# State-space layer with gating, then three-branch attention, in split float32

A Trainium2 kernel in Tile, and a series of changes to it. Each change is traced through the code, then its result is given.

The projections' matrix products are mostly three matmuls each over operands split into a rounded high part and a remainder, so that they act as float32. `Weights` streams units of up to 128 x 1024 through three `wr` slots, splits each one, mostly into an `hl` slot, and hands it to the loop that multiplies it. `layer0_in` runs the input projections while `Background.tick` advances generators on several lanes, which emit the state-space work between the matmuls; `project_out` adds the residual and normalises, and `layer1_in` runs the attention. Tile pools give the buffers their slots and Tile makes the semaphores, so the emission order of writes and reads decides which data an instruction sees and which slot it must wait for.

## The inputs

The reference program's inputs, by name, type and shape:

~~~text
x: float32 [1, 512, 2048]
a_w_in: float32 [1, 2048, 2048]
a_lam_re: float32 [1, 64, 64]
a_lam_im: float32 [1, 64, 64]
a_log_dt: float32 [1, 64]
a_b_re: float32 [1, 64, 64, 16]
a_b_im: float32 [1, 64, 64, 16]
a_c_re: float32 [1, 64, 16, 64]
a_c_im: float32 [1, 64, 16, 64]
a_d: float32 [1, 1024]
a_w_glu: float32 [1, 1024, 1024]
a_b_glu: float32 [1, 1024]
a_w_out: float32 [1, 1024, 2048]
kv_w: float32 [2048, 3072]
cmp_pos_k: float32 [32, 128]
cmp_w1_k: float32 [4096, 128]
cmp_w2_k: float32 [128, 128]
cmp_pos_v: float32 [32, 128]
cmp_w1_v: float32 [4096, 128]
cmp_w2_v: float32 [128, 128]
b_w_in: float32 [1, 2048, 8240]
b_w_out: float32 [1, 2048, 2048]
ln_g: float32 [2, 2048]
ln_b: float32 [2, 2048]
~~~

## The kernel

This version passes the check below. Parts that the changes do not touch are left out, as marked.

~~~python
import math
from collections import deque
from contextlib import ExitStack
import numpy as np
import concourse.bass as bass
import concourse.tile as tile
from concourse import mybir
from concourse.masks import make_identity
F32 = mybir.dt.float32
F32R = mybir.dt.float32r
I32 = mybir.dt.int32
AF = mybir.ActivationFunctionType
OP = mybir.AluOpType
AX = mybir.AxisListType
PSUM = bass.MemoryType.PSUM
DRAM = bass.MemoryType.DRAM
T = 512
D = 2048
KD = D // 128
E = 1024
KE = E // 128
G = 64
GP = 8
L = 8
NCH = T // L
NH = 16
NKV = 4
ALPHA = 4.0 ** 0.25
LN_EPS = 1e-5
NEG = -1e30
MAGIC = 12582912.0
class Weights:
    RAW, HL = 3, 3
    def __init__(self, nc, pool, units):
        self.nc, self.pool, self.units = nc, pool, units
        self.extra, self.side, self.whole = {}, {}, set()
        self.pool_units = set()
        self.by_dma = set()
        self.raw, self.hl = {}, {}
        self.nd = self.ns = 0
    def _dma(self):
        i = self.nd
        ap = self.units[i]
        t = self.pool.tile([128, 1024], F32, tag="wr", name="wr", bufs=self.RAW)
# ... lines 45 to 48 left out
    def _split(self):
# ... lines 50 to 52 left out
        if i in self.side:
            pool, k = self.side[i]
            t = pool.tile([128, k, 2 * (n // k)], F32R, name="wside")
            h, l = t[:, :, :n // k], t[:, :, n // k:]
            r = r[:, :n].rearrange("p (k m) -> p k m", k=k)
            self.nc.scalar.copy(h, r)
            self.nc.vector.tensor_tensor(l, r, h.bitcast(F32), OP.subtract)
            self.hl[i] = t
            self.ns += 1
            return
        pool, tag, bufs = self.extra.get(i, (self.pool, "", self.HL))
        hl = pool.tile([128, 2, 1024], F32R, tag="hl" + tag, name="hl", bufs=bufs)
        h, l = hl[:, 0], hl[:, 1]
        self.nc.scalar.copy(h[:, :n], r[:, :n])
        if i in self.by_dma:
            self.nc.scalar.mul(l[:, :n], h[:, :n].bitcast(F32), -1.0)
            self.nc.gpsimd.dma_start(l[:, :n], self.units[i], accum_op=OP.add)
        else:
            eng = self.nc.gpsimd if i in self.pool_units else self.nc.vector
            eng.tensor_tensor(l[:, :n], r[:, :n], h[:, :n].bitcast(F32), OP.subtract)
        self.hl[i] = hl if i in self.whole else (h, l)
        self.ns += 1
    def ahead(self, i, loads=RAW - 1):
        i = min(i, len(self.units) - 1)
        while self.ns <= i:
            while self.nd <= min(self.ns + loads, len(self.units) - 1):
                self._dma()
            self._split()
        while self.nd <= min(self.ns + loads, len(self.units) - 1):
            self._dma()
    def get(self, i, ahead=2, loads=RAW - 1):
        self.ahead(i + ahead, loads)
        return self.hl.pop(i)
class Background:
    def __init__(self, lanes, in_turn=False):
        self.order = (lambda i: i) if in_turn else (lambda i: self.ready[i])
        self.lanes = [deque() for _ in range(lanes)]
        self.ready = [0] * lanes
        self.now = 0
    def add(self, lane, gen):
        self.lanes[lane].append(gen)
    def advance(self, lane):
        q, ended = self.lanes[lane], False
        while q:
            try:
                gap = next(q[0])
            except StopIteration:
                q.popleft()
                ended = True
                continue
            if gap is False:
                return ended
            self.ready[lane] = self.now + (GAP if gap is None else gap)
            return True
        return ended
    def step(self):
        for lane in sorted(range(len(self.lanes)), key=self.order):
            if self.advance(lane):
                return True
        return False
    def tick(self, n=3, most=1):
        self.now += n
        for lane in sorted(range(len(self.lanes)), key=self.order):
            if self.ready[lane] <= self.now and self.advance(lane):
                most -= 1
                if not most:
                    return
    def drain(self):
        while self.step():
            pass
        assert not any(self.lanes)
GAP = 18
REST = 21
GS = (12, 24, 24, 24, 24, 21, 24)
GC = (18, 18, 18)
GV = (24, 24, 24, 24, 24, 24)
LANES = (0, 2, 3, 1)
TICK = (3, 1)
def emit(tc, A, out):
    nc = tc.nc
    V, S, P, PE, SP = nc.vector, nc.scalar, nc.gpsimd, nc.tensor, nc.sync
    units, index = [], {}
    def add_units(name, ap, lo=0):
        for i in range(ap.shape[0]):
            index[name, i] = len(units)
            units.append(ap[i])
# ... lines 139 to 160 left out
    with ExitStack() as top:
        const = top.enter_context(tc.tile_pool(name="const", reuse_waits="tile", bufs=1))
        wp = top.enter_context(tc.tile_pool(name="wp", reuse_waits="tile", bufs=1))
        xp = top.enter_context(tc.tile_pool(name="xp", reuse_waits="tile", bufs=1))
        dram = top.enter_context(tc.tile_pool(name="dram", bufs=1, space=DRAM))
        W = Weights(nc, wp, units)
# ... lines 167 to 169 left out
        sz_d = dram.tile([KE, 128, T], F32, name="sz_d")
        x1_d = dram.tile([4, 128, D], F32, name="x1_d")
        y_d = dram.tile([NH, 128, T], F32, name="y_d")
        with ExitStack() as sc:
            yh, yl, yscope = layer0_in(c, sc, sz_d)
        with yscope, ExitStack() as sc:
            xh, xl = project_out(c, sc, index["w_out"], OUT0, KE, yh, yl, lambda k: None, A["x"], A["ln_g"][0],
                                 A["ln_b"][0], x1_d, True)
        with ExitStack() as sc:
            y = layer1_in(c, sc, seq, xh, xl, y_d)
        with ExitStack() as sc:
            y.pool = sc.enter_context(tc.tile_pool(name="yr", reuse_waits="tile", bufs=5, side="right"))
            project_out(c, sc, index["b_w_out"], OUT1, NH, y.h, y.l, y.prep, x1_d, A["ln_g"][1], A["ln_b"][1], out, False)
class Core:
    def __init__(self, tc, A, W, index, const, xp):
        self.tc, self.nc, self.A, self.W, self.index, self.xp = tc, tc.nc, A, W, index, xp
        self.ident = const.tile([128, 128], F32, name="ident")
        make_identity(self.nc, self.ident)
    def mm3(self, o, sh, sl, mh, ml, start, stop):
        PE = self.nc.tensor
        PE.matmul(o, sh, mh, start=start, stop=False)
        PE.matmul(o, sh, ml, start=False, stop=False)
        PE.matmul(o, sl, mh, start=False, stop=stop)
    def split(self, src, h, l):
        self.nc.scalar.copy(h, src)
        self.nc.vector.tensor_tensor(l, src, h.bitcast(F32), OP.subtract)
def horner(V, out, x, c):
    V.tensor_scalar(out, x, c[-1], None, OP.mult)
    for k in range(len(c) - 2, -1, -1):
        V.scalar_tensor_tensor(out, out, c[k], x, OP.add, OP.mult)
def exp_f32(V, x, n, r, p, ni, out):
    V.tensor_scalar(r, x, -87.0, 88.7, OP.max, OP.min)
    V.tensor_scalar(n, r, 1.4426950408889634, MAGIC, OP.mult, OP.add)
    V.tensor_scalar(n, n, -MAGIC, None, OP.add)
    V.scalar_tensor_tensor(r, n, -0.693359375, r, OP.mult, OP.add)
    V.scalar_tensor_tensor(r, n, 2.12194440e-4, r, OP.mult, OP.add)
    yield
    horner(V, p, r, [1.0 / math.factorial(k) for k in range(1, 9)])
    yield
    V.tensor_scalar(n, n, 127.0, 8388608.0, OP.add, OP.mult)
    V.tensor_copy(ni, n)
    V.scalar_tensor_tensor(p, p, 1.0, ni.bitcast(F32), OP.add, OP.mult)
    V.tensor_scalar(n, x, -87.0, None, OP.is_ge)
    V.tensor_tensor(out, p, n, OP.mult)
    yield
def pi_parts():
# ... lines 216 to 226 left out
    return parts
def sincos_f32(V, th, k, r, s, t, u, sin_o, cos_o):
    V.tensor_scalar(k, th, 1.0 / math.pi, MAGIC, OP.mult, OP.add)
    V.tensor_scalar(k, k, -MAGIC, None, OP.add)
    src = th
    for c in pi_parts():
        V.scalar_tensor_tensor(r, k, -c, src, OP.mult, OP.add)
        src = r
    yield
    V.tensor_scalar(t, k, 0.5, -0.25, OP.mult, OP.add)
    V.tensor_scalar(t, t, MAGIC, None, OP.add)
    V.tensor_scalar(t, t, -MAGIC, None, OP.add)
    V.scalar_tensor_tensor(t, t, -2.0, k, OP.mult, OP.add)
    V.tensor_scalar(t, t, -2.0, 1.0, OP.mult, OP.add)
    V.tensor_tensor(s, r, r, OP.mult)
    yield
    f = math.factorial
    horner(V, u, s, [(-1.0) ** k / f(2 * k + 1) for k in range(1, 8)])
    V.scalar_tensor_tensor(u, u, 1.0, r, OP.add, OP.mult)
    V.tensor_tensor(sin_o, u, t, OP.mult)
    yield
    horner(V, u, s, [(-1.0) ** k / f(2 * k) for k in range(1, 8)])
    V.scalar_tensor_tensor(cos_o, u, 1.0, t, OP.add, OP.mult)
    yield
def paced(gen, gap):
    for _ in gen:
        yield gap
PAD = 16 * (L - 1)
class S5:
    def __init__(self, c, sc, gT, bg):
        tc = c.tc
        self.bg, self.U = bg, {}
        self.u_d = c.dram.tile([8, GP, 16, L, NCH], F32, name="u_d")
        self.y_d = c.dram.tile([8, L, 16, GP, NCH], F32, name="ys_d")
        self.c, self.tc, self.nc, self.A, self.ident, self.gT = c, tc, tc.nc, c.A, c.ident, gT
        self.p1 = sc.enter_context(tc.tile_pool(name="s5p", reuse_waits="tile", bufs=1, side="right"))
        self.tb = sc.enter_context(tc.tile_pool(name="s5t", reuse_waits="tile", bufs=1, side="right"))
        self.ps = sc.enter_context(tc.tile_pool(name="s5ps", reuse_waits="tile", bufs=1, space=PSUM, side="right"))
        self.tab, self.raw, self.rot = {}, {}, {}
        self.summed = self.done = -1
        self.turned = False
        self.banks = False
        self.k_d = c.dram.tile([8, GP, 16, PAD + 128], F32, name="k_d")
        zero = self.tb.tile([64, PAD], F32, tag="ta", name="zero")
        self.nc.gpsimd.memset(zero, 0.0)
        self.nc.gpsimd.dma_start(self.k_d[:, :, :, :PAD].rearrange("t g c n -> (t g) c n"),
                                 zero.unsqueeze(1).to_broadcast([64, 16, PAD]))
    def load(self, ct):
        if ct >= 8 or ct in self.raw:
            return
        raw = self.tb.tile([128, 4, GP, 16], F32, tag="raw", name="raw", bufs=2)
        self.nc.gpsimd.dma_start(raw, self.A["bc"][ct])
        dk = self.tb.tile([16, GP, 16], F32, tag="dk", name="dk", bufs=2)
        self.nc.gpsimd.dma_start(dk, self.A["d"][ct].partition_broadcast(16))
        self.raw[ct] = raw, dk
    def params(self):
        nc, A, p1 = self.nc, self.A, self.p1
        V, S, P, SP = nc.vector, nc.scalar, nc.gpsimd, nc.sync
        scratch = self.tb.tile([128, 18, G], F32, tag="W1", name="scratch", bufs=2)
        pw = self.tb.tile([128, 17 * G], F32, tag="tb", name="pw")
        slot = iter(range(18))
        def new(nm):
            return scratch[:, next(slot)]
        lr, li, ld = new("lr"), new("li"), new("ld")
        for h in range(2):
            P.dma_start(lr[64 * h:64 * h + 64], A["lam_re"])
            P.dma_start(li[64 * h:64 * h + 64], A["lam_im"])
        P.dma_start(ld, A["log_dt"].partition_broadcast(128))
        sg = p1.tile([128, 1], F32, name="sg")
        V.memset(sg[0:64], 1.0)
        V.memset(sg[64:128], -1.0)
        self.sg = sg
        dt, x, mag, th = new("dt"), new("x"), new("mag"), new("th")
        a, b, c, d = new("ta"), new("tb"), new("tc"), new("td")
        e = new("te")
        ni = new("ni").bitcast(I32)
        yield
        yield from exp_f32(V, ld, a, b, c, ni, dt)
        V.tensor_tensor(x, lr, dt, OP.mult)
        V.tensor_tensor(th, li, dt, OP.mult)
        sn, cs = new("sn"), new("cs")
        yield from sincos_f32(V, th, a, b, c, d, e, sn, cs)
        self.load(0)
        self.bg.add(2, self.turns(cs, sn, e, ld, dt, new("tf"), th, new("tg"), new("th2")))
        yield from exp_f32(V, x, a, b, c, ni, mag)
        yield
        X = pw[:, 512:].rearrange("p (g n) -> p g n", n=9)
        Y = p1.tile([128, G, 9], F32, name="Y")
        Xs = p1.tile([128, G, 9], F32, name="Xs")
        V.memset(X[:, :, 0:1], 1.0)
        V.memset(Y[:, :, 0:1], 0.0)
        ar, ai = X[:, :, 1], Y[:, :, 1]
        V.tensor_tensor(ar, mag, cs, OP.mult)
        V.tensor_tensor(ai, mag, sn, OP.mult)
        yield
        V.tensor_tensor(a, lr, lr, OP.mult)
        V.tensor_tensor(b, li, li, OP.mult)
        V.tensor_tensor(a, a, b, OP.add)
        inv = x
        V.reciprocal(inv, a)
        am1 = d
        V.tensor_scalar(am1, ar, -1.0, None, OP.add)
        cr = p1.tile([128, G], F32, name="cr")
        sci = p1.tile([128, G], F32, name="sci")
        V.tensor_tensor(a, am1, lr, OP.mult)
        V.tensor_tensor(b, ai, li, OP.mult)
        V.tensor_tensor(a, a, b, OP.add)
        V.tensor_tensor(cr, a, inv, OP.mult)
# ... lines 335 to 361 left out
        m8 = p1.tile([128, G], F32, name="m8")
# ... lines 363 to 367 left out
    def turns(self, cs, sn, c, u0, u1, u2, u3, d, e):
        P, p1 = self.nc.gpsimd, self.p1
        RB = p1.tile([128, 2, G, 8], F32, name="RB")
        RA = p1.tile([128, 2, G, 4], F32, name="RA")
        self.RA, self.RB = RA, RB
        for R in (RA, RB):
            P.memset(R[:, 0, :, 0], 1.0)
            P.memset(R[:, 1, :, 0], 0.0)
        c0, s0 = cs, sn
        for j in range(1, 8):
            if j < 3:
                dc, ds_ = (u0, u1) if j == 1 else (u2, u3)
            else:
                R, at = (RB, 1 << (j - 3)) if j < 6 else (RA, 1 << (j - 6))
                dc, ds_ = R[:, 0, :, at], R[:, 1, :, at]
            P.tensor_tensor(c, c0, s0, OP.subtract)
            P.tensor_tensor(d, c0, s0, OP.add)
            P.tensor_tensor(e, c0, s0, OP.mult)
            P.tensor_tensor(dc, c, d, OP.mult)
            P.tensor_scalar(ds_, e, 2.0, None, OP.mult)
            c0, s0 = dc, ds_
            yield TPACE
            if j % 2 == 0:
                continue
            P.tensor_tensor(c, dc, dc, OP.mult)
            P.tensor_tensor(d, ds_, ds_, OP.mult)
            P.tensor_tensor(c, c, d, OP.add)
            P.tensor_scalar(c, c, -0.5, 1.5, OP.mult, OP.add)
            P.tensor_tensor(dc, dc, c, OP.mult)
            P.tensor_tensor(ds_, ds_, c, OP.mult)
            yield TPACE
        t = self.tb.tile([128, 2, G, 8], F32, tag="rt1", name="rtmp")
        def turn(Co, So, C, Sn, cn, sn_, t):
            P.tensor_tensor(t[:, 0], Sn, sn_, OP.mult)
            P.tensor_tensor(t[:, 1], C, sn_, OP.mult)
            P.tensor_tensor(Co, C, cn, OP.mult)
            P.tensor_tensor(Co, Co, t[:, 0], OP.subtract)
            P.tensor_tensor(So, Sn, cn, OP.mult)
            P.tensor_tensor(So, So, t[:, 1], OP.add)
        for R, n in ((RB, 2), (RB, 4), (RA, 2)):
            sh = [128, G, n - 1]
            turn(*(R[:, i, :, n + 1:2 * n] for i in range(2)), *(R[:, i, :, 1:n] for i in range(2)),
                 *(R[:, i, :, n:n + 1].to_broadcast(sh) for i in range(2)), t[:, :, :, :n - 1])
            yield TPACE
        turn(*(RB[:, i] for i in range(2)), *(RB[:, i] for i in range(2)),
             *(z.unsqueeze(2).to_broadcast([128, G, 8]) for z in (u2, u3)), t)
        yield TPACE
        for R in (RA, RB):
            P.tensor_scalar(R[:, 1], R[:, 1], self.sg, None, OP.mult)
        self.nsb = p1.tile([128, G, 8], F32, name="nsb")
        P.tensor_scalar(self.nsb, RB[:, 1], -1.0, None, OP.mult)
        self.turned = True
        yield 1
    def rotation(self, ct):
        V, S, tb = self.nc.vector, self.nc.scalar, self.tb
        gs = slice(ct * GP, ct * GP + GP)
        M = NCH // 2
        CS = tb.tile([128, 2, GP, NCH], F32, tag="CS", name="CS")
        t = tb.tile([128, 2, GP, M], F32, tag="rt1", name="rt1")
# ... lines 427 to 438 left out
    def tables(self, ct):
        nc, tb = self.nc, self.tb
        V, S, P, PE, SP = nc.vector, nc.scalar, nc.gpsimd, nc.tensor, nc.sync
        gs = slice(ct * GP, ct * GP + GP)
        t = {}
        def new(nm, shape, bufs=1, tag=None):
            t[nm] = tb.tile([128] + shape, F32, tag=tag or nm, name=nm, bufs=bufs)
            return t[nm]
# ... lines 447 to 464 left out
        kd = tb.tile([16, GP, 16], F32, tag="kd", name="kd")
# ... lines 466 to 483 left out
        kp = tb.tile([16, GP, L, 16], F32, tag="kp", name="kp")
        kps = self.ps.tile([16, GP * 128], F32, tag="y", name="kps")
# ... lines 486 to 503 left out
        for half in range(2):
            qps = self.ps.tile([128, 4, 128], F32, tag="tp", name="qps", bufs=2)
# ... lines 506 to 510 left out
    def bring(self, ct):
        SP = self.nc.sync
# ... lines 513 to 515 left out
        U = self.tb.tile([128, GP, NCH], F32, tag="U", name="U", bufs=2)
# ... lines 517 to 526 left out
    def apply(self, ct):
        nc, tb = self.nc, self.tb
        V, S, P, PE, SP = nc.vector, nc.scalar, nc.gpsimd, nc.tensor, nc.sync
        U, t = self.U.pop(ct), self.tab.pop(ct)
        C, Sn = self.rot.pop(ct)
        def turn(o, x, y, op):
            for i in (0, 64):
                V.tensor_tensor(o[i:i + 64], x[i:i + 64], y[64 - i:128 - i], op)
        s1 = self.ps.tile([128, GP, NCH], F32, tag="s1", name="s1", bufs=2)
# ... lines 536 to 539 left out
        e1 = tb.tile([128, GP, NCH], F32, tag="e1", name="e1")
        e2 = tb.tile([128, GP, NCH], F32, tag="e2", name="e2")
        H = tb.tile([128, GP, NCH], F32, tag="H", name="H")
        M8 = tb.tile([128, GP, NCH], F32, tag="M8", name="M8")
# ... lines 544 to 549 left out
        def fl(z):
            return z.rearrange("p g k -> p (g k)")
# ... lines 552 to 559 left out
        ys = self.ps.tile([128, GP, NCH], F32, tag="s1", name="yps", bufs=2)
# ... lines 561 to 566 left out
        gy = tb.tile([128, GP, NCH], F32, tag="H", name="gy")
# ... lines 568 to 571 left out
    def chain(self):
        yield from paced(self.params(), PACE)
        t, p, r = self.tables(0), self.tables(1), self.rotation(0)
        for what in START:
            if what == "r":
                while not self.turned:
                    yield False
                next(r)
            elif what == "b":
                while not self.banks:
                    yield False
            elif what in "tp":
                next({"t": t, "p": p}[what])
            yield SLOT
        for ct in range(8):
            while ct not in self.U:
                yield False
            a = self.apply(ct)
            r = self.rotation(ct + 1) if ct < 7 else iter(())
            t = p
            p = self.tables(ct + 2) if ct < 6 else iter(())
            for step in CYCLE.split():
                for what in step:
                    next({"a": a, "t": t, "p": p, "r": r}[what], None)
                yield SLOT
XL_DVE = (0, 1, 10, 11, 12, 13, 14, 15)
TPACE = 8
PACE = 9
DMA_FROM = 11
EARLY = 2
ESPLIT = -4
UA = 1
SLOT = 3
START = 'ttttttb....ttttt.rprppp'
CYCLE = 'a a t a t a tt t rt ar a t a p a p ap p'
L0_TILES = [('u', 4), ('z', 0), ('u', 5), ('z', 1), ('u', 6), ('z', 2), ('z', 3), ('u', 7), ('z', 4), ('z', 5), ('z', 6), ('z', 7)]
def layer0_in(c, sc, sz_d):
    tc, nc, A, W, index, mm3, split = c.tc, c.nc, c.A, c.W, c.index, c.mm3, c.split
    V, S, P, PE, SP = nc.vector, nc.scalar, nc.gpsimd, nc.tensor, nc.sync
    xh = c.xp.tile([128, KD, T], F32R, tag="xh", name="xh")
    xl = c.xp.tile([128, KD, T], F32R, tag="xl", name="xl")
    left = ExitStack()
    g_p = left.enter_context(tc.tile_pool(name="gp", reuse_waits="tile", bufs=1))
    gT = g_p.tile([128, KE, T], F32, name="gT")
    pj = left.enter_context(tc.tile_pool(name="pj", reuse_waits="tile", bufs=2, space=PSUM))
    right = ExitStack()
    st = right.enter_context(tc.tile_pool(name="st", reuse_waits="tile", bufs=1, side="right"))
    bg = Background(4)
    s5 = S5(c, right, gT, bg)
    def z_out(n, ps):
        z = st.tile([128, T], F32, tag="z", name="z", bufs=2)
        S.activation(z, ps, AF.Tanh, scale=0.5)
        yield 9
        V.scalar_tensor_tensor(z, z, 1.0, ps, OP.add, OP.mult)
        SP.dma_start(sz_d[n], z)
        yield 1
    def u_out(n, ps):
        S.copy(gT[:, n].rearrange("p (s k) -> p s k", s=L), ps.rearrange("p (k s) -> p s k", s=L)[:, ::-1])
    def u_back(n):
        S.dma_start(s5.u_d[n].rearrange("g c s k -> (g c) (s k)"), gT[:, n])
        bg.add(1, s5.bring(n))
    def by_time(a):
        return a.rearrange("p (s k) -> p k s", s=L)
    def split_g(k):
        split(by_time(gT[:, k]), *(z.rearrange("p (k s) -> p k s", s=L) for z in gs[k]))
    spare = ("z", "z", "U", "U", "e1", "e2", "H")
    xr = {}
    def load_x(k):
        if k < KD:
            i = k % len(spare)
            pool = st if i < 2 else s5.tb
            xr[k] = pool.tile([128, T], F32, tag=spare[i], name="xr", bufs=spare.count(spare[i]))
            SP.dma_start(xr[k], A["xT"][k])
    bg.add(0, s5.chain())
    pss = [pj.tile([128, T], F32, tag="ps", name="ps") for _ in range(2)]
    pss += [s5.ps.tile([128, T], F32, tag="tp", name="ps", bufs=2) for _ in range(2)]
    load_x(0)
    W.ahead(0, 0)
    for k in (1, 2):
        load_x(k)
    for u, ks in enumerate([(0,), (1,)] + [(k, k + 1) for k in range(2, KD, 2)]):
        h, l = W.get(u, 0, 1)
        for k in ks:
            load_x(k + 3)
            x = xr.pop(k)
            S.copy(xh[:, k], x)
            (V if k in XL_DVE else P).tensor_tensor(xl[:, k], x, xh[:, k].bitcast(F32), OP.subtract)
            if k == ks[-1]:
                W.ahead(u + 1)
            for n in range(4):
                lo = 512 * (k - ks[0]) + 128 * n
                ns = slice(lo, lo + 128)
                mm3(pss[n], h[:, ns], l[:, ns], xh[:, k], xl[:, k], k == 0, k == KD - 1)
                bg.tick()
    for n in range(4):
# ... lines 667 to 672 left out
    gs = [tuple(g_p.tile([128, T], F32R, tag=f"g{k}{z}", name="g") for z in "hl") for k in range(EARLY)]
    for what in L0_TILES:
# ... lines 675 to 677 left out
        ps = pj.tile([128, T], F32, tag="ps", name="ps")
        for u in range(2):
            h, l = W.get(index[what] + u, 1)
            for k in range(8):
                if k == 2:
                    W.ahead(index[what] + u + 2)
                kk = 8 * u + k
                ks = slice(k * 128, k * 128 + 128)
                mm3(ps, h[:, ks], l[:, ks], xh[:, kk], xl[:, kk], kk == 0, kk == 15)
                bg.tick(3, 2)
        n = what[1]
# ... lines 689 to 691 left out
        else:
            bg.add(3, z_out(n, ps))
            bg.advance(3)
    gh = c.xp.tile([128, KE, T], F32R, tag="xh", name="gh")
    gl = c.xp.tile([128, KE, T], F32R, tag="xl", name="gl")
    gs += [(gh[:, k], gl[:, k]) for k in range(EARLY, KE)]
    pss, hls = [], []
    for n in range(2):
        pss.append(pj.tile([128, T], F32, tag="ps", name="ps"))
        hls.append(W.get(index["w_glu", n], 1))
    for k in range(KE):
# ... lines 703 to 706 left out
        for n in range(2):
            h, l = hls[n]
            ks = slice(k * 128, k * 128 + 128)
            mm3(pss[n], h[:, ks], l[:, ks], *gs[k], k == 0, k == KE - 1)
        bg.tick(6)
    bg.drain()
    right.close()
    c.first = c.scope.enter_context(tc.tile_pool(name="first", reuse_waits="tile", bufs=1, side="right")).tile([128, 2, T], F32, name="first")
    yscope = ExitStack()
    y_p = yscope.enter_context(tc.tile_pool(name="yp", reuse_waits="tile", bufs=1, side="right"))
    yh = y_p.tile([128, KE, T], F32R, name="yh")
    yl = y_p.tile([128, KE, T], F32R, name="yl")
    gt = left.enter_context(tc.tile_pool(name="gst", reuse_waits="tile", bufs=2))
    bias = gt.tile([128, KE], F32, name="bias", bufs=1)
# ... lines 721 to 723 left out
    def load_z(n):
        if n < KE:
            zs[n] = gt.tile([128, T], F32, tag="z", name="z", bufs=3)
            SP.dma_start(zs[n], sz_d[n])
    load_z(0)
    load_z(1)
    for n in range(KE):
# ... lines 731 to 733 left out
        else:
            h, l = W.get(index["w_glu", n])
            ps = pj.tile([128, T], F32, tag="ps", name="ps")
# ... lines 737 to 742 left out
        sig = gt.tile([128, T], F32, tag="sig", name="sig")
# ... lines 744 to 750 left out
def project_out(c, sc, u0, steps, K, yh, yl, prep, x_res, ln_g, ln_b, x_out, turn):
    tc, nc, W, mm3, split, ident = c.tc, c.nc, c.W, c.mm3, c.split, c.ident
    V, S, P, PE, SP = nc.vector, nc.scalar, nc.gpsimd, nc.tensor, nc.sync
    st = sc.enter_context(tc.tile_pool(name="ost", reuse_waits="tile", bufs=1))
    pj = sc.enter_context(tc.tile_pool(name="opj", reuse_waits="tile", bufs=6, space=PSUM))
    pt = sc.enter_context(tc.tile_pool(name="opt", reuse_waits="tile", bufs=2, space=PSUM))
    n_u = K // 2
    u1 = u0 + len(steps) * n_u
    n_x = n_u - (2 if turn else 3)
    for i in range(n_x):
        W.extra[u1 - n_u + i] = (st, "x", n_x)
        if turn:
            W.extra[u1 + 1 + i] = (st, "x", 2)
    gb = st.tile([128, D], F32, name="gb")
    bb = st.tile([128, D], F32, name="bb")
    P.dma_start(gb, ln_g.partition_broadcast(128))
    P.dma_start(bb, ln_b.partition_broadcast(128))
    v = st.tile([128, 4, D], F32, name="v")
    stats = st.tile([128, 4, 4, 6], F32, name="stats")
    mv = st.tile([128, 4, 2], F32, name="mv")
    rs = st.tile([128, 4, 3], F32, name="rs")
    eps = st.tile([128, 1], F32, name="eps")
    P.memset(eps, LN_EPS)
    if turn:
        W.pool_units.update(u1 + i for i in OPOOL)
    res = {}
    n_res = 3 if turn else 2
    xq = [(cc, t) for cc, ts in steps for t in ts]
    def load_res():
        if xq:
            cc, t = xq.pop(0)
            xr = st.tile([128, 512], F32, tag="xr", name="xr", bufs=n_res)
            SP.dma_start(xr, x_res[t, :, cc * 512:cc * 512 + 512])
            res[cc, t] = xr
    for _ in range(n_res):
        load_res()
    def add(cc, t, ps):
        cs = slice(cc * 512, cc * 512 + 512)
        V.scalar_tensor_tensor(v[:, t, cs], res.pop((cc, t)), ALPHA, ps, OP.mult, OP.add)
        V.bn_stats(stats[:, t, cc], v[:, t, cs])
        load_res()
    if turn:
        xh = c.xp.tile([128, KD, T], F32R, tag="xh", name="x1h")
        xl = c.xp.tile([128, KD, T], F32R, tag="xl", name="x1l")
    turned = [0] * 4
    fg = FG[turn]
    def finish(t):
# ... lines 798 to 841 left out
        for cc in range(4):
            tp = pt.tile([128, 4, 128], F32, name="tp")
# ... lines 844 to 851 left out
    def done(cc, t, ps):
        add(cc, t, ps)
        if cc == 3:
            bg.add(t, finish(t))
            bg.advance(t)
    for step, (cc, tiles) in enumerate(steps):
        us = u0 + step * n_u
        ps = {t: pj.tile([128, 512], F32, tag="ps", name="ps") for t in tiles}
        def part(u, t, h, l):
            for k2 in range(2):
                k = 2 * u + k2
                ks = slice(k2 * 512, k2 * 512 + 512)
                ts = slice(t * 128, t * 128 + 128)
                mm3(ps[t], yh[:, k, ts], yl[:, k, ts], h[:, ks], l[:, ks], k == 0, k == K - 1)
                bg.tick(3, 2)
        last = step == len(steps) - 1
        for u in range(0 if last else n_u):
            if step == 0 and u == 2:
                S.activation(rs[:, 0, 0:1], eps, AF.Sqrt)
            if step == 0:
                for k in range(2 * u + 2 if u else 0, min(2 * u + 4, K)):
                    prep(k)
            early = u >= n_u - 3 and step == len(steps) - 2 and not turn
            h, l = W.get(us + u, u - 1 if early else 2)
            for t in tiles:
                part(u, t, h, l)
        if last:
            hl = [W.get(us + i, n_u - 1 - i) for i in range(n_u)]
        for t in tiles:
            for i in range(n_u if last else 0):
                part(i, t, *hl[i])
                if t == 3 and turn:
                    W.ahead(u1 + i)
            done(cc, t, ps[t])
    if not turn:
        bg.drain()
        return
    ps = [pj.tile([128, T], F32, tag="ps", name="ps") for _ in range(2)]
    hl = [W.get(u1 + i, 3 - i) for i in range(4)]
    for half in range(2):
        ts = slice(256 * half, 256 * half + 256)
        while min(turned[2 * half:2 * half + 2]) < 4:
            bg.step()
        for n in range(2):
            for kk in range(KD):
                h, l = hl[2 * n + kk // 8]
                ks = slice(kk % 8 * 128, kk % 8 * 128 + 128)
                mm3(ps[n][:, ts], h[:, ks], l[:, ks], xh[:, kk, ts], xl[:, kk, ts], kk == 0, kk == KD - 1)
                bg.tick(1.5)
    bg.drain()
    for n in range(2):
        S.copy(c.first[:, n], ps[n])
    return xh, xl
POUT = 0
FG = {True: (9, 1, 9, 6), False: (4, 3)}
LN_HOW = {True: ('pddp', 'dppd', 'mdmm', 'dmmm'), False: ('dddd', 'dddd', 'dddd', 'dddd')}
OPOOL = (0, 1, 2, 3)
TWO = 11
YOUT = 1
def layer1_sequence():
    def kv(c, g):
        return ("kv", c, g)
# ... lines 914 to 928 left out
OFF = {3: 0, 2: 512, 1: 896}
SCORES = (
# ... lines 931 to 938 left out
class Attention:
    def __init__(self, c, sc, y_d):
# ... lines 941 to 943 left out
        self.st = sc.enter_context(tc.tile_pool(name="ast", reuse_waits="tile", bufs=1, side="right"))
        self.pp = sc.enter_context(tc.tile_pool(name="aps", reuse_waits="tile", bufs=1, space=PSUM, side="right"))
        nc, st = tc.nc, self.st
        V, P = nc.vector, nc.gpsimd
        self.causal = st.tile([128, 128], F32, name="causal")
# ... lines 949 to 951 left out
        self.cadd = st.tile([128, 4, 32], F32, name="cadd")
        self.cval = st.tile([128, 4, 32], F32, name="cval")
# ... lines 954 to 957 left out
        self.gate = st.tile([128, 4, 48], F32, name="gate")
# ... lines 959 to 965 left out
    def gates(self, gt):
        yield
        gps = self.pp.tile([128, 4, 96], F32, tag="pt", name="gps", bufs=2)
# ... lines 969 to 975 left out
    def need(self, cond):
        while not cond():
            yield False
    def kc_tiles(self, c, pool):
        V, S, P, SP = self.nc.vector, self.nc.scalar, self.nc.gpsimd, self.nc.sync
        self.cp = pool
        kh = pool.tile([128, 16, 130], F32R, tag=f"kch{c}", name="kch")
        kl = pool.tile([128, 16, 130], F32R, tag=f"kcl{c}", name="kcl")
        pos = pool.tile([128, 32], F32, tag=f"pos{c}", name="pos")
        P.dma_start(pos, self.A["cmp_pos"][c])
        for i in range(2):
            self.split(pos[:, 16 * i:16 * i + 16], kh[:, :, 129 * i], kl[:, :, 129 * i])
        w2 = pool.tile([128, 128], F32, tag=f"w2{c}", name="w2")
        P.dma_start(w2, self.A["cmp_w2"][c])
        w2h = pool.tile([128, 128], F32R, tag=f"w2h{c}", name="w2h")
        w2l = pool.tile([128, 128], F32R, tag=f"w2l{c}", name="w2l")
        self.split(w2, w2h, w2l)
        self.cw2[c] = w2h, w2l
        self.kc[c] = kh, kl
    def ready(self, what):
        if what[0] == "q":
            return what[1] < 3 or self.scored >= what[1] - 3
        if what[0] == "z":
            return what[2] < 2 or (what[1], what[2] - 2) not in self.z
        return what[1] < 2 or what[2] < 2 or self.past_v.get(what[2] - 2, 0) == 8
    def kc_in(self, c, g, ps):
        kh, kl = self.kc[c]
        self.split(ps.rearrange("p (m r) -> p r m", r=16),
                   *(z[:, :, 1:129].rearrange("p r (m g) -> p r m g", g=NKV)[:, :, :, g] for z in (kh, kl)))
    def compress(self, c, i, W, u):
        PE = self.nc.tensor
        kh, kl = self.kc[c]
        if i == 0:
            self.cps[c] = self.pp.tile([128, 2, 2, 128], F32, tag=f"o{c}", name="cps")
# ... lines 1010 to 1021 left out
    def compress_end(self, c):
        V, S, P, PE = self.nc.vector, self.nc.scalar, self.nc.gpsimd, self.nc.tensor
        st, cp, mm3, split = self.st, self.cp, self.mm3, self.split
        o = self.cps.pop(c)
        a = cp.tile([126, 2, 128], F32, tag="ca", name="ca")
# ... lines 1027 to 1029 left out
        ap = self.pp.tile([128, 2, 126], F32, tag="pt", name="cap", bufs=2)
        for half in range(2):
            PE.transpose(ap[:, half], a[:, half], self.ident[0:126, 0:126])
        at = cp.tile([128, 126], F32, tag="cat", name="cat")
        b = cp.tile([128, 1], F32, tag="cb", name="cb")
        t = cp.tile([128, NKV, 32], F32, tag="ct", name="ct")
# ... lines 1036 to 1041 left out
        th = cp.tile([128, NKV, 3, 32], F32R, tag="cth", name="cth")
        tl = cp.tile([128, NKV, 3, 32], F32R, tag="ctl", name="ctl")
# ... lines 1044 to 1048 left out
        p2 = self.pp.tile([128, 4, 128], F32, tag="pt", name="p2", bufs=2)
        if c == 0:
            mm3(p2[:, 0], w2h, w2l, th[:, :, 0], tl[:, :, 0], True, True)
            kc = st.tile([128, NKV, 2, 32], F32R, name="kcmp")
# ... lines 1053 to 1056 left out
        else:
# ... lines 1058 to 1060 left out
            vc = st.tile([96, NKV, 128], F32R, name="vcmp")
# ... lines 1062 to 1065 left out
    def kcmp_in(self, g):
        if self.kcmp is not None:
            for z in range(2):
                self.nc.gpsimd.tensor_copy(self.keys[g][z][:, T:T + 32], self.kcmp[:, g, z])
    def kv_in(self, c, g, ps):
        st, S = self.st, self.nc.scalar
        if c % 2 == 0:
            if g not in self.keys:
                self.keys[g] = [st.tile([128, 2 * T + 32], F32R, tag=f"keys{z}", name="keys", bufs=2) for z in "hl"]
# ... lines 1075 to 1078 left out
            else:
                self.split(ps[:, ::-1], *(k[:, :T].rearrange("p (i n) -> p i n", i=4) for k in self.keys[g]))
            self.kv[c, g] = True
            return None
        vt = st.tile([128, T], F32, tag="vt", name="vt", bufs=2)
        S.copy(vt, ps)
        def turn():
            yield
            tp = self.pp.tile([128, 4, 128], F32, tag="pt", name="tp", bufs=2)
            for i in range(4):
                self.nc.tensor.transpose(tp[:, i], vt[:, i * 128:i * 128 + 128], self.ident)
            vh = st.tile([128, 4, 128], F32R, tag=f"vh{c}", name="vh", bufs=2)
            vl = st.tile([128, 4, 128], F32R, tag=f"vl{c}", name="vl", bufs=2)
            self.split(tp, vh, vl)
            self.kv[c, g] = (vh, vl)
            yield
        return turn()
    def q_in(self, h, ps):
        st = self.wk
        qh = st.tile([128, T], F32R, tag="qh", name="qh", bufs=3)
        ql = st.tile([128, T], F32R, tag="ql", name="ql", bufs=3)
# ... lines 1100 to 1102 left out
    def z_in(self, b, h, ps):
        z = self.wk.tile([128, T], F32, tag=f"z{b}", name="z", bufs=2)
        self.nc.scalar.activation(z, ps, AF.Tanh, scale=0.5)
        self.nc.vector.scalar_tensor_tensor(z, z, 1.0, ps, OP.add, OP.mult)
        self.z[b, h] = z
    def add(self, b, h, o):
        V, P = self.nc.vector, self.nc.gpsimd
        z = self.z.pop((b, h))
        if h not in self.y:
            y = self.wk.tile([128, T], F32, tag="y", name="y", bufs=2)
            self.y[h] = [y, 1]
            V.tensor_tensor(y, o, z, OP.mult)
            return
        y = self.y[h]
        V.tensor_tensor(z, o, z, OP.mult)
        P.tensor_tensor(y[0], y[0], z, OP.add)
        y[1] += 1
        if y[1] == 3:
            (P if YOUT else self.nc.sync).dma_start(self.y_d[h], y[0])
    def room(self, b, h):
        return (b, h) in self.z and self.turn(h)
    def turn(self, h):
        return h < 2 or self.y[h - 2][1] == 3
    def scores(self, h):
        V, S = self.nc.vector, self.nc.scalar
# ... lines 1128 to 1133 left out
        pc = st.tile([128, 4, 32], F32, tag="pc", name="pc", bufs=2)
        m = st.tile([128, 2, 4], F32, tag="m", name="m", bufs=2)
        for gap, (b, blocks, last) in zip(GS, SCORES):
            yield from self.need(lambda: all(self.past_p[i] >= h - len(b) for i in b))
            for i in b:
                if len(b) > 1:
                    if i == 1:
                        first = st.tile([128, 2, 128], F32, tag="p0", name="p0", bufs=2)
                    self.p[h, i] = {0: first[:, i - 1]}
                    self.sums[h, i] = st.tile([128, 4], F32, tag=f"r{i}", name="r", bufs=2)
                elif 1 not in self.p[h, i]:
                    p = st.tile([128, 1152], F32, tag=f"p{i}", name="p")
                    self.p[h, i].update({j: p[:, OFF[j]:OFF[j] + 128 * (j + 1)] for j in (1, 2, 3)})
            s = pp.tile([128, 512], F32, tag="s", name="s", bufs=2)
# ... lines 1148 to 1173 left out
    def exp(self, h, b, i, s, m):
        self.nc.vector.tensor_reduce(m[:, b - 1, i:i + 1], s, AX.X, OP.max, negate=True)
        self.nc.scalar.activation(self.p[h, b][i], s, AF.Exp, bias=m[:, b - 1, i:i + 1],
                                  accum_out=self.sums[h, b][:, i:i + 1])
    def cmp(self, h):
        V, S, P, PE, SP = self.nc.vector, self.nc.scalar, self.nc.gpsimd, self.nc.tensor, self.nc.sync
# ... lines 1180 to 1183 left out
        p3 = st.tile([128, 4, 3, 32], F32, tag="p3", name="p3")
        m = st.tile([128, 4], F32, tag="mc", name="mc")
        r = st.tile([128, 4], F32, tag="rc", name="rc")
# ... lines 1187 to 1200 left out
        tp = pp.tile([128, 512], F32, tag="pt", name="tp", bufs=2)
        for i in range(4):
            PE.transpose(tp[0:96, 128 * i:128 * i + 128], p3[:, i].rearrange("p z n -> p (z n)"), ident)
        ph = st.tile([96, 512], F32R, name="pch")
# ... lines 1205 to 1209 left out
        o = pp.tile([128, T], F32, tag=f"o{slot}", name="o")
# ... lines 1211 to 1214 left out
    def full(self, h, b):
        V, S, P, PE, SP = self.nc.vector, self.nc.scalar, self.nc.gpsimd, self.nc.tensor, self.nc.sync
# ... lines 1217 to 1229 left out
        for j in range(5):
            if j < 4:
                n = 128 * (4 - j)
                tp = pp.tile([128, 512], F32, tag="pt", name="tp", bufs=2)
# ... lines 1234 to 1236 left out
                ph = st.tile([128, 512], F32R, tag=f"ph{b}", name="ph", bufs=2)
                pl = st.tile([128, 512], F32R, tag=f"pl{b}", name="pl", bufs=2)
# ... lines 1239 to 1242 left out
            if j > 0:
                if o is None:
                    yield from self.need(lambda: self.outs and self.turn(h))
                    slot = self.outs.pop()
                    o = pp.tile([128, T], F32, tag=f"o{slot}", name="o")
# ... lines 1248 to 1255 left out
SCALE = 128.0 ** -0.5
def layer1_in(c, sc, seq, xh, xl, y_d):
    tc, nc, A, W, index, mm3, split = c.tc, c.nc, c.A, c.W, c.index, c.mm3, c.split
    V, S, P, PE, SP = nc.vector, nc.scalar, nc.gpsimd, nc.tensor, nc.sync
    pj = sc.enter_context(tc.tile_pool(name="pj1", reuse_waits="tile", bufs=2, space=PSUM))
    at = Attention(c, sc, y_d)
    W.ahead(index[seq[2]] + 1)
    bg = Background(4)
    cscope = ExitStack()
    cp = cscope.enter_context(tc.tile_pool(name="cmpp", reuse_waits="tile", bufs=1))
    W.side[index["gate",]] = (cp, KD)
    W.whole.update(index["cmp", i, j] for i in range(2) for j in range(4))
    at.kc_tiles(0, cp)
    for n in range(2):
        at.kc_in(0, n, c.first[:, n])
    for what in seq[2:]:
        u0 = index[what]
        if what[0] == "gate":
            w = W.get(u0)
            ps = pj.tile([128, T], F32, tag="ps", name="ps")
            for k in range(KD):
# ... lines 1277 to 1281 left out
            gt = cp.tile([96, T], F32, name="gt")
# ... lines 1283 to 1292 left out
        ps = pj.tile([128, T], F32, tag="ps", name="ps")
# ... lines 1294 to 1300 left out
        if what == ("q", 0):
            bg.drain()
            cscope.close()
            at.wk = sc.enter_context(tc.tile_pool(name="awk", reuse_waits="tile", bufs=1))
# ... lines 1305 to 1325 left out
class Heads:
    def __init__(self, c, y_d, first):
        self.c, self.y_d, self.first, self.yr, self.pool = c, y_d, first, {}, None
        for k in range(4):
            self.load(k)
    def load(self, k):
        if k < NH:
            self.yr[k] = self.first.tile([128, T], F32, tag=("qh", "ql")[k % 2], name="yr", bufs=3) if k < 4 else \
                self.pool.tile([128, T], F32, tag="yr", name="yr")
            self.c.nc.sync.dma_start(self.yr[k], self.y_d[k])
    def begin(self):
        self.h = self.c.xp.tile([128, NH, T], F32R, tag="xh", name="y1h")
        self.l = self.c.xp.tile([128, NH, T], F32R, tag="xl", name="y1l")
        for k in range(2):
            self.split(k)
    def split(self, k):
        self.c.split(self.yr.pop(k), self.h[:, k], self.l[:, k])
    def prep(self, k):
        self.load(k + 4)
        if k >= 2:
            self.split(k)
def tiles_by_column(w):
    K, N = w.shape
    return np.ascontiguousarray(
        w.reshape(K // 1024, 8, 128, N // 128, 128).transpose(3, 0, 2, 1, 4)).reshape(-1, 128, 1024)
def tiles_by_row(w):
    K, N = w.shape
    return np.ascontiguousarray(
        w.reshape(K // 256, 2, 128, N // 512, 512).transpose(3, 0, 2, 1, 4)).reshape(-1, 128, 1024)
def layout(x, a_w_in, a_lam_re, a_lam_im, a_log_dt, a_b_re, a_b_im, a_c_re, a_c_im, a_d, a_w_glu, a_b_glu, a_w_out,
           kv_w, cmp_pos_k, cmp_w1_k, cmp_w2_k, cmp_pos_v, cmp_w1_v, cmp_w2_v, b_w_in, b_w_out, ln_g, ln_b):
    def both(p, q):
        return np.concatenate([p, q], 0)
# ... lines 1359 to 1387 left out
def build(nc, arrays):
    A = {n: nc.dram_tensor(n, a.shape, mybir.dt.from_np(a.dtype), kind="ExternalInput").ap()
         for n, a in arrays.items()}
    out = nc.dram_tensor("out", (4, 128, D), F32, kind="ExternalOutput").ap()
    with tile.TileContext(nc) as tc:
        with tc.manual_schedule():
            emit(tc, A, out)
# ... lines 1395 to 1404 left out
~~~

## The check

Each version is built for the chip and then run in the instruction-level simulator with its race detector on. The run must end, and the outputs must be finite and agree with the reference within bounds. A version can fail by a data race (a PSUM bank conflict among them), a semaphore race, a deadlock, NaN or inf, wrong values, a read of memory that it has not written, or a refusal by the build. The simulator fills memory that was never written with NaN and refuses most reads of bytes that still belong to an earlier tile. Tile gives a tile its slot at its first write; tiles of one tag take their slots in the order in which the code first writes them, while other ready work may be reordered; a deadlock over slots is found when the kernel is built.

## Change 1, to the kernel above

This one passes the check and is taken as given; some later changes start from it.

~~~diff
--- before.py
+++ after.py
@@ -303,12 +303,12 @@
         yield
         yield from exp_f32(V, ld, a, b, c, ni, dt)
         V.tensor_tensor(x, lr, dt, OP.mult)
+        yield from exp_f32(V, x, a, b, c, ni, mag)
         V.tensor_tensor(th, li, dt, OP.mult)
         sn, cs = new("sn"), new("cs")
         yield from sincos_f32(V, th, a, b, c, d, e, sn, cs)
         self.load(0)
-        self.bg.add(2, self.turns(cs, sn, e, ld, dt, new("tf"), th, new("tg"), new("th2")))
-        yield from exp_f32(V, x, a, b, c, ni, mag)
+        self.bg.add(2, self.turns(cs, sn, e, ld, dt, x, th, new("tf"), new("tg")))
         yield
         X = pw[:, 512:].rearrange("p (g n) -> p g n", n=9)
         Y = p1.tile([128, G, 9], F32, name="Y")
@@ -322,7 +322,7 @@
         V.tensor_tensor(a, lr, lr, OP.mult)
         V.tensor_tensor(b, li, li, OP.mult)
         V.tensor_tensor(a, a, b, OP.add)
-        inv = x
+        inv = new("inv")
         V.reciprocal(inv, a)
         am1 = d
         V.tensor_scalar(am1, ar, -1.0, None, OP.add)
@@ -387,7 +387,7 @@
             P.tensor_scalar(ds_, e, 2.0, None, OP.mult)
             c0, s0 = dc, ds_
             yield TPACE
-            if j % 2 == 0:
+            if j < 2:
                 continue
             P.tensor_tensor(c, dc, dc, OP.mult)
             P.tensor_tensor(d, ds_, ds_, OP.mult)
@@ -595,15 +595,15 @@
                     next({"a": a, "t": t, "p": p, "r": r}[what], None)
                 yield SLOT
 XL_DVE = (0, 1, 10, 11, 12, 13, 14, 15)
-TPACE = 8
+TPACE = 2
 PACE = 9
-DMA_FROM = 11
+DMA_FROM = 9
 EARLY = 2
 ESPLIT = -4
 UA = 1
 SLOT = 3
 START = 'ttttttb....ttttt.rprppp'
-CYCLE = 'a a t a t a tt t rt ar a t a p a p ap p'
+CYCLE = 'a a t a t a tt rt t ar t a a p a p ap p'
 L0_TILES = [('u', 4), ('z', 0), ('u', 5), ('z', 1), ('u', 6), ('z', 2), ('z', 3), ('u', 7), ('z', 4), ('z', 5), ('z', 6), ('z', 7)]
 def layer0_in(c, sc, sz_d):
     tc, nc, A, W, index, mm3, split = c.tc, c.nc, c.A, c.W, c.index, c.mm3, c.split
@@ -756,9 +756,8 @@
     pt = sc.enter_context(tc.tile_pool(name="opt", reuse_waits="tile", bufs=2, space=PSUM))
     n_u = K // 2
     u1 = u0 + len(steps) * n_u
-    n_x = n_u - (2 if turn else 3)
-    for i in range(n_x):
-        W.extra[u1 - n_u + i] = (st, "x", n_x)
+    for i in range(2):
+        W.extra[u1 - 4 + i] = (st, "x", 2)
         if turn:
             W.extra[u1 + 1 + i] = (st, "x", 2)
     gb = st.tile([128, D], F32, name="gb")
@@ -774,15 +773,14 @@
     if turn:
         W.pool_units.update(u1 + i for i in OPOOL)
     res = {}
-    n_res = 3 if turn else 2
     xq = [(cc, t) for cc, ts in steps for t in ts]
     def load_res():
         if xq:
             cc, t = xq.pop(0)
-            xr = st.tile([128, 512], F32, tag="xr", name="xr", bufs=n_res)
+            xr = st.tile([128, 512], F32, tag="xr", name="xr", bufs=3)
             SP.dma_start(xr, x_res[t, :, cc * 512:cc * 512 + 512])
             res[cc, t] = xr
-    for _ in range(n_res):
+    for _ in range(3):
         load_res()
     def add(cc, t, ps):
         cs = slice(cc * 512, cc * 512 + 512)
@@ -864,22 +862,21 @@
                 ts = slice(t * 128, t * 128 + 128)
                 mm3(ps[t], yh[:, k, ts], yl[:, k, ts], h[:, ks], l[:, ks], k == 0, k == K - 1)
                 bg.tick(3, 2)
-        last = step == len(steps) - 1
-        for u in range(0 if last else n_u):
+        last = 4 if step == len(steps) - 1 else 0
+        for u in range(n_u - last):
             if step == 0 and u == 2:
                 S.activation(rs[:, 0, 0:1], eps, AF.Sqrt)
             if step == 0:
                 for k in range(2 * u + 2 if u else 0, min(2 * u + 4, K)):
                     prep(k)
-            early = u >= n_u - 3 and step == len(steps) - 2 and not turn
-            h, l = W.get(us + u, u - 1 if early else 2)
+            h, l = W.get(us + u)
             for t in tiles:
                 part(u, t, h, l)
         if last:
-            hl = [W.get(us + i, n_u - 1 - i) for i in range(n_u)]
+            hl = [W.get(u1 - 4 + i, 3 - i) for i in range(4)]
         for t in tiles:
-            for i in range(n_u if last else 0):
-                part(i, t, *hl[i])
+            for i in range(last):
+                part(n_u - 4 + i, t, *hl[i])
                 if t == 3 and turn:
                     W.ahead(u1 + i)
             done(cc, t, ps[t])
@@ -904,7 +901,7 @@
     return xh, xl
 POUT = 0
 FG = {True: (9, 1, 9, 6), False: (4, 3)}
-LN_HOW = {True: ('pddp', 'dppd', 'mdmm', 'dmmm'), False: ('dddd', 'dddd', 'dddd', 'dddd')}
+LN_HOW = {True: ('pddp', 'dppd', 'mdmm', 'dmmm'), False: ('ppdd', 'ppdd', 'ppdd', 'pddd')}
 OPOOL = (0, 1, 2, 3)
 TWO = 11
 YOUT = 1
~~~

## Change 2, to the kernel above

~~~diff
--- before.py
+++ after.py
@@ -60,8 +60,12 @@
             self.hl[i] = t
             self.ns += 1
             return
-        pool, tag, bufs = self.extra.get(i, (self.pool, "", self.HL))
-        hl = pool.tile([128, 2, 1024], F32R, tag="hl" + tag, name="hl", bufs=bufs)
+        extra = self.extra.get(i, (self.pool, "", self.HL))
+        if callable(extra):
+            hl = extra()
+        else:
+            pool, tag, bufs = extra
+            hl = pool.tile([128, 2, 1024], F32R, tag="hl" + tag, name="hl", bufs=bufs)
         h, l = hl[:, 0], hl[:, 1]
         self.nc.scalar.copy(h[:, :n], r[:, :n])
         if i in self.by_dma:
@@ -177,6 +181,7 @@
                                  A["ln_b"][0], x1_d, True)
         with ExitStack() as sc:
             y = layer1_in(c, sc, seq, xh, xl, y_d)
+        c.first_scope.close()
         with ExitStack() as sc:
             y.pool = sc.enter_context(tc.tile_pool(name="yr", reuse_waits="tile", bufs=5, side="right"))
             project_out(c, sc, index["b_w_out"], OUT1, NH, y.h, y.l, y.prep, x1_d, A["ln_g"][1], A["ln_b"][1], out, False)
@@ -711,10 +716,12 @@
         bg.tick(6)
     bg.drain()
     right.close()
-    c.first = c.scope.enter_context(tc.tile_pool(name="first", reuse_waits="tile", bufs=1, side="right")).tile([128, 2, T], F32, name="first")
+    c.first_scope = ExitStack()
+    c.first = c.first_scope.enter_context(tc.tile_pool(name="first", reuse_waits="tile", bufs=1, side="right")).tile([128, FIRST, T], F32, name="first")
     yscope = ExitStack()
     y_p = yscope.enter_context(tc.tile_pool(name="yp", reuse_waits="tile", bufs=1, side="right"))
-    yh = y_p.tile([128, KE, T], F32R, name="yh")
+    c.y_p = y_p
+    yh = y_p.tile([128, KE, T], F32R, tag="yh", name="yh")
     yl = y_p.tile([128, KE, T], F32R, name="yl")
     gt = left.enter_context(tc.tile_pool(name="gst", reuse_waits="tile", bufs=2))
     bias = gt.tile([128, KE], F32, name="bias", bufs=1)
@@ -759,8 +766,16 @@
     n_x = n_u - (2 if turn else 3)
     for i in range(n_x):
         W.extra[u1 - n_u + i] = (st, "x", n_x)
-        if turn:
+    if turn:
+        for i in range(2):
             W.extra[u1 + 1 + i] = (st, "x", 2)
+        late = []
+        def behind_y(i):
+            if not late:
+                late.append(c.y_p.tile([128, KE, T], F32R, tag="yh", name="hly"))
+            return late[0][:, 4 * i:4 * i + 4].rearrange("p k t -> p (k t)").rearrange("p (z n) -> p z n", z=2)
+        for i in range(2):
+            W.extra[u1 + 4 + i] = lambda i=i: behind_y(i)
     gb = st.tile([128, D], F32, name="gb")
     bb = st.tile([128, D], F32, name="bb")
     P.dma_start(gb, ln_g.partition_broadcast(128))
@@ -773,8 +788,9 @@
     P.memset(eps, LN_EPS)
     if turn:
         W.pool_units.update(u1 + i for i in OPOOL)
+        W.by_dma.update(u1 + i for i in (4, 5))
     res = {}
-    n_res = 3 if turn else 2
+    n_res = 2
     xq = [(cc, t) for cc, ts in steps for t in ts]
     def load_res():
         if xq:
@@ -882,27 +898,30 @@
                 part(i, t, *hl[i])
                 if t == 3 and turn:
                     W.ahead(u1 + i)
+            if t == 3 and turn:
+                W.ahead(u1 + 2 * FIRST - 1)
             done(cc, t, ps[t])
     if not turn:
         bg.drain()
         return
-    ps = [pj.tile([128, T], F32, tag="ps", name="ps") for _ in range(2)]
-    hl = [W.get(u1 + i, 3 - i) for i in range(4)]
+    ps = [pj.tile([128, T], F32, tag="ps", name="ps") for _ in range(FIRST)]
+    hl = [W.get(u1 + i, 2 * FIRST - 1 - i) for i in range(2 * FIRST)]
     for half in range(2):
         ts = slice(256 * half, 256 * half + 256)
         while min(turned[2 * half:2 * half + 2]) < 4:
             bg.step()
-        for n in range(2):
+        for n in range(FIRST):
             for kk in range(KD):
                 h, l = hl[2 * n + kk // 8]
                 ks = slice(kk % 8 * 128, kk % 8 * 128 + 128)
                 mm3(ps[n][:, ts], h[:, ks], l[:, ks], xh[:, kk, ts], xl[:, kk, ts], kk == 0, kk == KD - 1)
                 bg.tick(1.5)
     bg.drain()
-    for n in range(2):
+    for n in range(FIRST):
         S.copy(c.first[:, n], ps[n])
     return xh, xl
 POUT = 0
+FIRST = 3
 FG = {True: (9, 1, 9, 6), False: (4, 3)}
 LN_HOW = {True: ('pddp', 'dppd', 'mdmm', 'dmmm'), False: ('dddd', 'dddd', 'dddd', 'dddd')}
 OPOOL = (0, 1, 2, 3)
@@ -1080,7 +1099,7 @@
                 self.split(ps[:, ::-1], *(k[:, :T].rearrange("p (i n) -> p i n", i=4) for k in self.keys[g]))
             self.kv[c, g] = True
             return None
-        vt = st.tile([128, T], F32, tag="vt", name="vt", bufs=2)
+        vt = st.tile([128, T], F32, tag="vt", name="vt", bufs=1)
         S.copy(vt, ps)
         def turn():
             yield
@@ -1259,16 +1278,16 @@
     V, S, P, PE, SP = nc.vector, nc.scalar, nc.gpsimd, nc.tensor, nc.sync
     pj = sc.enter_context(tc.tile_pool(name="pj1", reuse_waits="tile", bufs=2, space=PSUM))
     at = Attention(c, sc, y_d)
-    W.ahead(index[seq[2]] + 1)
+    W.ahead(index[seq[FIRST]] + 1)
     bg = Background(4)
     cscope = ExitStack()
     cp = cscope.enter_context(tc.tile_pool(name="cmpp", reuse_waits="tile", bufs=1))
     W.side[index["gate",]] = (cp, KD)
     W.whole.update(index["cmp", i, j] for i in range(2) for j in range(4))
     at.kc_tiles(0, cp)
-    for n in range(2):
+    for n in range(FIRST):
         at.kc_in(0, n, c.first[:, n])
-    for what in seq[2:]:
+    for what in seq[FIRST:]:
         u0 = index[what]
         if what[0] == "gate":
             w = W.get(u0)
~~~

The change computes three layer-1 projections instead of two at the end of `project_out`, splits two units into the slot of `yh`, scopes `first` separately, and gives `vt` one buffer. Two things are to be checked: whether each `vt` has its transposes emitted before the next `kv_in` writes that slot, and whether every matmul reading `yh` is emitted before `behind_y`'s tile is first written.

`S.copy(vt, ps)` and its transposes belong to layer 1, emitted after the first `project_out`; the stop comes inside that call.

`W.ahead(u1 + 2 * FIRST - 1)` stands outside `range(n_u if last else 0)`, so it fires in every step that holds tile 3. `OUT0` is not printed; taking each step to hold row tiles 0 to 3 in order, the burst comes in step 0, before `done` for tile 3. The copies into the tile of `behind_y` thus precede later matmuls on `yh`, a second fault; they queue on `S` behind earlier splits, which stop first.

Count units from `u0`, four to a step, with four row tiles. `W.get` has split units 0 to 5; the burst emits 6 onward. After step 1 the three `hl` slots hold 8, 9 and 10, and the `scalar.copy` of 11 waits for the matmuls of 8. Unit 8 fills one tile of step 2; the next finds all six `opj` slots held: tile 3 of step 0, four of step 1, and that one. Tile 3 is released by `add` on `V`, emitted after the subtraction of 11, which needs the waiting copy. `build` runs `emit` inside `tc.manual_schedule()`, so each engine keeps the order in which its instructions are emitted, and the circle is closed.

Verdict: it deadlocks.

Result: the version deadlocked.

~~~text
DeadlockException: Deadlock detected!
Tile hl_2902 (needed by I-2903, InstTensorCopy from kernel.py::70) is waiting for a slot of tag 'hl' (without tag= or offset=, a tile's tag is its name) of pool 'wp' (bufs=3); all of that tag's slots are held by hl_2887, hl_2892, hl_2897.
Tile ps_3079 (needed by I-3088, InstMatmult from kernel.py::195) is waiting for a slot of tag 'ps' (without tag= or offset=, a tile's tag is its name) of pool 'opj' (bufs=6); all of that tag's slots are held by ps_2747, ps_2962, ps_2963, ps_2964, ps_2965, ps_3078.
Tile wr_2905 (needed by I-2906, InstDMACopy from kernel.py::46) is waiting for a slot of tag 'wr' (without tag= or offset=, a tile's tag is its name) of pool 'wp' (bufs=3); all of that tag's slots are held by wr_2890, wr_2895, wr_2900.
[cut]
~~~

## Change 3, on top of change 1

~~~diff
--- before.py
+++ after.py
@@ -621,10 +621,8 @@
     def z_out(n, ps):
         z = st.tile([128, T], F32, tag="z", name="z", bufs=2)
         S.activation(z, ps, AF.Tanh, scale=0.5)
-        yield 9
         V.scalar_tensor_tensor(z, z, 1.0, ps, OP.add, OP.mult)
         SP.dma_start(sz_d[n], z)
-        yield 1
     def u_out(n, ps):
         S.copy(gT[:, n].rearrange("p (s k) -> p s k", s=L), ps.rearrange("p (k s) -> p s k", s=L)[:, ::-1])
     def u_back(n):
@@ -677,10 +675,8 @@
                 split_g(k)
         ps = pj.tile([128, T], F32, tag="ps", name="ps")
         for u in range(2):
-            h, l = W.get(index[what] + u, 1)
+            h, l = W.get(index[what] + u)
             for k in range(8):
-                if k == 2:
-                    W.ahead(index[what] + u + 2)
                 kk = 8 * u + k
                 ks = slice(k * 128, k * 128 + 128)
                 mm3(ps, h[:, ks], l[:, ks], xh[:, kk], xl[:, kk], kk == 0, kk == 15)
@@ -690,8 +686,7 @@
             u_out(n, ps)
             u_back(n)
         else:
-            bg.add(3, z_out(n, ps))
-            bg.advance(3)
+            z_out(n, ps)
     gh = c.xp.tile([128, KE, T], F32R, tag="xh", name="gh")
     gl = c.xp.tile([128, KE, T], F32R, tag="xl", name="gl")
     gs += [(gh[:, k], gl[:, k]) for k in range(EARLY, KE)]
~~~

The change makes `z_out` a plain function called directly after each z projection, and replaces the mid-loop `W.ahead` with the default two-unit lookahead in `W.get`. Two things are to be checked: whether the three `hl` slots suffice when `W.get` splits two units ahead before the current unit's matmuls, and whether `z_out` finishes with `ps` and `z` before their slots are next written.

`W.get(i)` calls `self.ahead(i + 2)`, so at most units `i`, `i + 1` and `i + 2` are held in `hl`, which has `RAW, HL = 3, 3`. Each unit of this loop is read by eight `mm3` calls, all emitted before the next `W.get`. Unit `i + 2` therefore takes the slot of `i - 1`, whose matmuls already stand earlier in the code. The last call leaves the first two `w_glu` units split, and `W.get(index["w_glu", n], 1)` then adds one more, in the slot of the last z unit. Raw loads reach two units past the next split, three `wr` tiles for three slots.

`z_out` now holds no `yield`, so `z_out(n, ps)` runs its whole body: `S.activation` reads `ps`, the `V` instruction reads it again, and `SP.dma_start(sz_d[n], z)` reads `z`. All three are emitted before the next `pj.tile`, and `ps` has two slots, so no matmul waits for a read emitted after it. Tag `z` has two slots as well, and the `xr` tiles that borrowed them were consumed in the first projection loop.

Verdict: it passes the check.

Result: the version passed the check.

## Change 4, on top of change 1

~~~diff
--- before.py
+++ after.py
@@ -690,8 +690,7 @@
             u_out(n, ps)
             u_back(n)
         else:
-            bg.add(3, z_out(n, ps))
-            bg.advance(3)
+            z_out(n, ps)
     gh = c.xp.tile([128, KE, T], F32R, tag="xh", name="gh")
     gl = c.xp.tile([128, KE, T], F32R, tag="xl", name="gl")
     gs += [(gh[:, k], gl[:, k]) for k in range(EARLY, KE)]
~~~

The change replaces queuing `z_out` on lane 3 and advancing that lane with the call `z_out(n, ps)` in the layer-0 tile loop. Two things are to be checked: whether the body of `z_out` executes through its `SP.dma_start` so that `sz_d[n]` is written before `load_z` reads it, and whether each `ps` is read before its `pj` slot is next written.

`z_out` still contains `yield 9` and `yield 1`, so Python treats it as a generator function. The call `z_out(n, ps)` builds a generator object, which is dropped at once; nothing calls `next` on it, as `bg.advance` did in the version it starts from, after `bg.add` had queued it. The `S.activation`, the `V.scalar_tensor_tensor` and `SP.dma_start(sz_d[n], z)` are thus never emitted, for any of the eight z tiles in `L0_TILES`. Later `load_z(0)` issues `SP.dma_start(zs[n], sz_d[n])` on DRAM that holds only the simulator's NaN fill.

The `pj` slots do not stop the build. A z tile's `ps` takes 48 matmuls and has no reader, so its slot depends on those matmuls alone, and the next tile opens with `kk == 0` as its start. Lane 3 stays empty, so the assertion in `bg.drain()` also holds. The build goes through, and all 128 x 512 floats that `load_z(0)` brings in are NaN.

Verdict: it produces NaN or inf.

Result: the version produced NaN or inf.

~~~text
NonfiniteError: sz_d_73 has 65536 nan elements, 100%
~~~
